# A change to a kernel

A Trainium2 kernel in Tile for eight cores. Each change is traced through the code before it is run; then its result is given, and at the end why.

## The inputs

From the reference program:

~~~python
D_MODEL = 1024
BATCH = 1
SEQ = 256
DEPTH = 2
HEAD_DIM = 64
BLOCK_Q = 128
A_HEADS = 8
A_KV_HEADS = 2
A_WINDOW = 128
B_HEADS = 8
B_KV_HEADS = 2
CMP_LEN = 32
CMP_STRIDE = 16
CMP_HIDDEN = 256
SLC_BLOCK = 64
SLC_TOPN = 8
B_WINDOW = 256
N_ATT_HEADS = A_HEADS + B_HEADS
A_Q_W = A_HEADS * HEAD_DIM
A_KV_W = A_KV_HEADS * HEAD_DIM
B_Q_W = B_HEADS * HEAD_DIM
B_KV_W = B_KV_HEADS * HEAD_DIM
N_GATES = 3 * B_HEADS
IN_SPLITS = (A_Q_W, A_KV_W, A_KV_W, B_Q_W, B_KV_W, B_KV_W, B_KV_W, B_KV_W, B_KV_W, B_KV_W, N_GATES)
IN_PROJ_W = sum(IN_SPLITS)
ATT_W = N_ATT_HEADS * HEAD_DIM
GMLP_W = D_MODEL
GMLP_GROUPS = 8
GMLP_CHUNK = 128
D_FF = 2816
N_EXPERTS = 8
TOP_K = 2
D_FF_EXPERT = 3584
MOE_BLOCK = 256
DN_ALPHA = (2.0 * DEPTH) ** 0.25
DN_BETA = (8.0 * DEPTH) ** -0.25
LN_EPS = 1e-5
N_EVEN = (DEPTH + 1) // 2
N_ODD = DEPTH // 2
kernel_name = 'hybrid_swa_nsa_gmlp_moe_deepnorm'
~~~

The reference program's inputs, by name, type and shape, before any split over the cores:

~~~text
x: bfloat16 [1, 256, 1024]
att_w_in: bfloat16 [1, 1024, 2072]
att_sinks: bfloat16 [1, 8]
cmp_pe_k: bfloat16 [1, 32, 64]
cmp_wk1: bfloat16 [1, 2048, 256]
cmp_wk2: bfloat16 [1, 256, 64]
cmp_pe_v: bfloat16 [1, 32, 64]
cmp_wv1: bfloat16 [1, 2048, 256]
cmp_wv2: bfloat16 [1, 256, 64]
att_w_o: bfloat16 [1, 1024, 1024]
ffn_w_gate: bfloat16 [1, 1024, 2816]
ffn_w_up: bfloat16 [1, 1024, 2816]
ffn_w_down: bfloat16 [1, 2816, 1024]
gmlp_w_in: bfloat16 [1, 1024, 2048]
gmlp_ln_g: bfloat16 [1, 1024]
gmlp_ln_b: bfloat16 [1, 1024]
gmlp_w_s: bfloat16 [1, 8, 128, 128]
gmlp_b_s: bfloat16 [1, 8, 128]
gmlp_w_out: bfloat16 [1, 1024, 1024]
moe_w_router: bfloat16 [1, 1024, 8]
moe_w_gate: bfloat16 [1, 8, 1024, 3584]
moe_w_up: bfloat16 [1, 8, 1024, 3584]
moe_w_down: bfloat16 [1, 8, 3584, 1024]
ln_g: bfloat16 [2, 2, 1024]
ln_b: bfloat16 [2, 2, 1024]
~~~

## The kernel

This version passes the check below. Lines that stand in the diff are not repeated here, as marked.

~~~python
import numpy as np
from concourse import mybir
import concourse.bass as bass
F32 = mybir.dt.float32
BF16 = mybir.dt.bfloat16
U32 = mybir.dt.uint32
ACT = mybir.ActivationFunctionType
ALU = mybir.AluOpType
AX = mybir.AxisListType
SYNC = mybir.DependencyInfo(mybir.DependencyClass.Sync, mybir.DependencyReason.DATA)
NOSYNC = mybir.DependencyInfo(mybir.DependencyClass.NoSync, mybir.DependencyReason.DATA)
GROUPS = [list(range(8))]
CORES = ("core_a", "core_b", "hbm")
ALPHA = float((2.0 * 2) ** 0.25)
EPS = 1e-5
# ... lines 16 to 22 stand in the diff
        "ffn_w_down": (None, CORES, None),
        "gmlp_ln_g": (None, CORES),
        "gmlp_ln_b": (None, CORES),
        "gmlp_w_s": (None, CORES, None, None),
        "gmlp_b_s": (None, CORES, None),
        "gmlp_w_out": (None, CORES, None),
        "moe_w_gate": (None, CORES, None, None),
        "moe_w_up": (None, CORES, None, None),
        "moe_w_down": (None, CORES, None, None),
    }
def _tables():
    bf = mybir.dt.np(BF16) if hasattr(mybir.dt, "np") else None
    import ml_dtypes
    bf = ml_dtypes.bfloat16
    q = np.arange(128)[:, None]
    k = np.arange(128)[None, :]
    diag = np.where(k <= q, q - k, BIG)
    off_a = np.where(k > q, 128 + q - k, BIG)
    off_b = 128 + q - k
    w = np.arange(16)[None, :]
    cmps = []
    for j in range(2):
        d = (j * 128 + q) - (16 * w + 31)
        cmps.append(np.where((d >= 0) & (w < 15), d, BIG))
    dist = np.concatenate([off_a, diag, off_b, diag] + cmps, axis=1).astype(np.float32)
    ident = np.eye(128, dtype=np.float32)
    upper = (np.arange(128)[:, None] < np.arange(128)[None, :]).astype(np.float32)
    ones = np.ones((128, 128), np.float32)
    avg = np.full((128, 128), 1.0 / 1024, np.float32)
    iota = np.broadcast_to(np.arange(256, dtype=np.float32)[None, :], (128, 256))
    tril_t = (np.arange(128)[:, None] <= np.arange(128)[None, :]).astype(np.float32)
    cb = np.concatenate([ident, upper, ones, avg, iota, tril_t, dist], axis=1).astype(bf)
    n = np.arange(1, 17, dtype=np.float32)
    slopes = (2.0 ** (-8.0 * n / 16)).astype(np.float32)
    per_core = np.zeros((8, 128, 8), np.float32)
    t = np.arange(128)
    for c in range(8):
        per_core[c, :, 0] = -slopes[c]
        per_core[c, :, 1] = -slopes[8 + c]
        per_core[c, :, 2] = c
        per_core[c, :, 3] = (t >= 31)
        per_core[c, :, 4] = 1.0
        per_core[c, :, 5] = EPS
    return cb, per_core
def kernel(tc, ins, outs):
    nc = tc.nc
    out = outs[0]
    TE, VE, SE, GP, SP = nc.tensor, nc.vector, nc.scalar, nc.gpsimd, nc.sync
    cb_np, pc_np = _tables()
    cb_d = nc.inline_tensor(cb_np, name="cb_table")
    pc_d = nc.inline_tensor(pc_np, name="pc_table")
    NCB = cb_np.shape[1]
    pid = nc.partition_id()
    grp = pid // 4
    import contextlib
    stack = contextlib.ExitStack()
    perm = stack.enter_context(tc.tile_pool(name="perm", bufs=1))
    psum = stack.enter_context(tc.tile_pool(name="psum", bufs=1, space=bass.MemoryType.PSUM))
    xch = stack.enter_context(tc.tile_pool(name="xch", bufs=1))
    def T(pool, shape, dt, name, **kw):
        return pool.tile(shape, dt, name=name, tag=kw.pop("tag", name), **kw)
    def bank(name, shape=(128, 512), dt=F32, tag="b1", bufs=8):
        return psum.tile(list(shape), dt, name=name, tag=tag, bufs=bufs)
    def quad(name):
        return [bank(f"{name}{q}", (128, 2, 256)) for q in range(4)]
    cb = T(perm, [128, NCB], BF16, "cb")
    ident = cb[:, 0:128]
    upper = cb[:, 128:256]
    ones = cb[:, 256:384]
    avg = cb[:, 384:512]
    iota = cb[:, 512:768]
    trilT = cb[:, 768:896]
    dist0 = 896
    pc = T(perm, [128, 8], F32, "pc")
    nslA, nslB, pidf = pc[:, 0:1], pc[:, 1:2], pc[:, 2:3]
    epst = pc[:, 5:6]
    wg = T(perm, [128, 8, 3584], BF16, "wg")
    wu0 = T(perm, [128, 8, 2048], BF16, "wu0")
    early = tc.tile_pool(name="early", bufs=1)
    E = early.__enter__()
    fpool = tc.tile_pool(name="fpool", bufs=1, side="right")
    Fp = fpool.__enter__()
    x_sb = T(E, [128, 2, 1024], BF16, "x_sb")
    xin = ins["x"][0].rearrange("(j p) d -> p j d", j=2)
    for j in range(2):
        SP.dma_start(out=x_sb[:, j], in_=xin[:, j])
    SE.dma_start(out=cb[:], in_=cb_d[:, :])
    SE.dma_start(out=pc[:], in_=pc_d[bass.ds(pid, 1), :, :].rearrange("o p f -> p (o f)"))
    vec = T(E, [98, 128], BF16, "vec")
    SE.dma_start(out=vec[0:32], in_=ins["ln_g"].rearrange("l i (c f) -> (l i c) f", f=128))
    SE.dma_start(out=vec[32:64], in_=ins["ln_b"].rearrange("l i (c f) -> (l i c) f", f=128))
    SE.dma_start(out=vec[64:80], in_=ins["cmp_pe_k"][0].rearrange("(m two) h -> m (two h)", two=2))
    SE.dma_start(out=vec[80:96], in_=ins["cmp_pe_v"][0].rearrange("(m two) h -> m (two h)", two=2))
    SE.dma_start(out=vec[96:97], in_=ins["gmlp_ln_g"][:, :])
    SE.dma_start(out=vec[97:98], in_=ins["gmlp_ln_b"][:, :])
    w_in = T(E, [128, 8, 643], BF16, "w_in")
# ... lines 119 to 130 stand in the diff
    wload(576, 1920, 64, grp * 64)
# ... lines 132 to 145 stand in the diff
    fg = T(Fp, [128, 8, 352], BF16, "fg")
    fu = T(Fp, [128, 8, 352], BF16, "fu")
    fd = T(Fp, [128, 3, 1024], BF16, "fd")
    SP.dma_start(out=fg[:], in_=ins["ffn_w_gate"][0].rearrange("(k p) n -> p k n", p=128))
    SP.dma_start(out=fu[:], in_=ins["ffn_w_up"][0].rearrange("(k p) n -> p k n", p=128))
    SP.dma_start(out=fd[:, 0:2], in_=ins["ffn_w_down"][0, 0:256].rearrange("(k p) n -> p k n", p=128))
    SP.dma_start(out=fd[0:96, 2], in_=ins["ffn_w_down"][0, 256:352])
    gw = T(Fp, [128, 8, 256], BF16, "gw")
    gsrc = ins["gmlp_w_in"][0].rearrange("(k p) n -> p k n", p=128)
    SP.dma_start(out=gw[:, :, 0:128], in_=gsrc[:, :, bass.ds(pid * 128, 128)])
    SP.dma_start(out=gw[:, :, 128:256], in_=gsrc[:, :, bass.ds(pid * 128 + 1024, 128)])
    gwo = T(Fp, [128, 1024], BF16, "gwo")
    SP.dma_start(out=gwo[:], in_=ins["gmlp_w_out"][0])
    w_s = T(E, [128, 128], BF16, "w_s")
    SP.dma_start(out=w_s[:], in_=ins["gmlp_w_s"][0, 0])
    bs_row = T(E, [1, 128], BF16, "bs_row")
    SP.dma_start(out=bs_row[:], in_=ins["gmlp_b_s"][0])
    lb_row = T(E, [1, 128], BF16, "lb_row")
    SP.dma_start(out=lb_row[:], in_=ins["gmlp_ln_b"][:, :])
# ... lines 165 to 182 stand in the diff
    TE.transpose(vps[:, 0:98], vec[:], ident[0:98, 0:98])
    vecT = T(perm, [128, 98], F32, "vecT")
    VE.tensor_copy(vecT[:], vps[:, 0:98])
    def ln_gb(l, i):
        o = (l * 2 + i) * 8
        return vecT[:, o : o + 8], vecT[:, 32 + o : 32 + o + 8]
    peK, peV = vecT[:, 64:80], vecT[:, 80:96]
    glnG, glnB = vecT[:, 96:97], vecT[:, 97:98]
    xT = T(E, [128, 8, 2, 128], BF16, "xT")
    for j in range(2):
        tp = bank(f"xtp{j}", (128, 8, 128), BF16)
        for c in range(8):
            TE.transpose(tp[:, c], x_sb[:, j, c * 128 : (c + 1) * 128], ident)
        if j == 0:
            VE.tensor_copy(xT[:, :, j], tp[:])
        else:
            SE.copy(xT[:, :, j], tp[:])
# ... lines 200 to 233 stand in the diff
        for h in range(2):
            rows = slice(0, 64) if h == 0 else slice(64, 128)
            src = lo if h == 0 else hi
            for half in range(2):
                v = src[:, 16 * half : 16 * half + 240].rearrange("p (w m two) -> p m w two", w=15, two=2)[:, :, :, h]
                VE.tensor_tensor(
                    dst[rows, half * 8 : half * 8 + 8],
                    v,
# ... lines 242 to 255 stand in the diff
    sW = T(E, [128, 2, 256], F32, "sW")
    sS = T(E, [128, 2, 256], F32, "sS")
    sC = T(E, [128, 2, 15], F32, "sC")
    eA = T(E, [128, 2, 256], BF16, "eA")
    eW = T(E, [128, 2, 256], BF16, "eW")
    eS = T(E, [128, 2, 256], BF16, "eS")
    eC = T(E, [128, 2, 15], BF16, "eC")
    def scores(name, lo, q_rows, kt):
        ps = bank(name, (128, 2, 256))
        rows = slice(q_rows, q_rows + 64)
        mm(ps[:, 0, 128:256], qT[rows, 0:128], kt[rows, 0:128])
        mm(ps[:, 1], qT[rows, 128:256], kt[rows, 0:256])
        return ps
    def soft(ps, s, e, bias, col, init):
        for j in range(2):
            sl = slice(128, 256) if j == 0 else slice(0, 256)
            VE.tensor_tensor_reduce(
                s[:, j, sl], ps[:, j, sl], bias[:, sl], -1.0, init, ALU.add, ALU.min, negm[:, col + j : col + j + 1]
            )
        for j in range(2):
            sl = slice(128, 256) if j == 0 else slice(0, 256)
            SE.activation(
# ... lines 278 to 335 stand in the diff
        mm(ps[:, 1], e[:, 1, 0:128], dg[:, col + 1])
        mm(ps[:, 2], e[:, 1, 128:256], dg[:, col + 1])
# ... lines 338 to 346 stand in the diff
    ptC = T(E, [15, 2, 128], BF16, "ptC_sb")
    VE.tensor_copy(ptC[:], psc[0:15])
    pot = bank("pot", (128, 2, 128))
    pot2 = bank("pot2", (128, 2, 128))
    mm(pot[0:64, 0], vv[:, 0, 0:64], ptA[:, 0])
    mm(pot[0:64, 1], vv[:, 0, 0:64], ptA[:, 1], stop=False)
    mm(pot[0:64, 1], vv[:, 1, 0:64], ptA[:, 2], start=False)
    for j in range(2):
        seq = []
        for off, pt in ((64, ptS), (128, ptW)):
            if j == 0:
                seq.append((vv[:, 0, off : off + 64], pt[:, 0]))
            else:
                seq.append((vv[:, 0, off : off + 64], pt[:, 1]))
                seq.append((vv[:, 1, off : off + 64], pt[:, 2]))
        seq.append((vcm[:], ptC[:, j]))
        for n, (l, r) in enumerate(seq):
            mm(pot2[64:128, j], l, r, start=n == 0, stop=n == len(seq) - 1)
# ... lines 365 to 380 stand in the diff
        d = T(xch, [128, 8, 256], BF16, name + "_d", tag="rcv", bufs=2)
        with tc.collective(replica_groups=GROUPS, shared_outs=[d[:]], sems=1) as cc:
            inc = cc.remote_dma_broadcast_einops(
                d[:], snd[:].rearrange("p s c t -> p (s c t)"), remote_sem=cc.sems[0], rearrange="R p (S f) -> S p R f"
# ... lines 385 to 397 stand in the diff
            mm(ps[:], ident, d[:, r], start=r == 0, stop=r == 7)
        ps3 = ps[:].rearrange("p (c t) -> p c t", t=32)
        zz = T(perm, [128, 8, 2, 32], BF16, name + "_zz", tag="ln_zz")
        VE.scalar_tensor_tensor(zz[:, :, 0], res, ALPHA, ps3, ALU.mult, ALU.add)
        SE.activation(zz[:, :, 1], zz[:, :, 0], ACT.Square)
        z = T(perm, [128, 8, 32], F32, name + "_z", tag="ln_z")
        VE.scalar_tensor_tensor(z[:], res, ALPHA, ps3, ALU.mult, ALU.add)
        st = bank(name + "_st", (128, 64))
        for c in range(8):
            mm(st[:], avg, zz[:, c].rearrange("p a t -> p (a t)"), start=c == 0, stop=c == 7)
        m2 = T(perm, [128, 32], F32, name + "_m2", tag="ln_m2")
        SE.activation(m2[:], st[:, 0:32], ACT.Square)
        g, b = ln_gb(l, i)
        zc = T(perm, [128, 8, 32], F32, name + "_zc", tag="ln_zc")
        VE.tensor_tensor(zc[:], z[:], st[:, 0:32].unsqueeze(1).to_broadcast([128, 8, 32]), ALU.subtract)
        var = T(perm, [128, 32], F32, name + "_var", tag="ln_var")
        VE.tensor_tensor(var[:], st[:, 32:64], m2[:], ALU.subtract)
        VE.tensor_scalar(var[:], var[:], 0.0, EPS, ALU.max, ALU.add)
        std = T(perm, [128, 32], F32, name + "_std", tag="ln_std")
        SE.activation(std[:], var[:], ACT.Sqrt)
# ... lines 418 to 439 stand in the diff
    VE.tensor_tensor(wsT[:], wst[:], trilT, ALU.mult)
    prs = bank("prs", (128, 128))
    mm(prs[0:1], ones[:, 0:1], wsT[:])
    rs_row = T(E, [1, 128], BF16, "rs_row")
    rs_lo = T(E, [1, 128], BF16, "rs_lo")
    rs_f = T(E, [1, 128], F32, "rs_f")
    VE.tensor_copy(rs_f[:], prs[0:1])
    VE.tensor_copy(rs_row[:], rs_f[:])
    VE.tensor_tensor(rs_lo[:], rs_f[:], rs_row[:], ALU.subtract)
    pB = bank("pB", (128, 128))
    mm(pB[:], lb_row[:], rs_row[:], stop=False)
    mm(pB[:], lb_row[:], rs_lo[:], start=False, stop=False)
    mm(pB[:], ones[0:1, :], bs_row[:], start=False)
    gB = T(perm, [128, 128], F32, "gB")
    VE.tensor_copy(gB[:], pB[:])
    early.__exit__(None, None, None)
    dpool = tc.tile_pool(name="dpool", bufs=1, reuse_waits="tile")
    D = dpool.__enter__()
# ... lines 458 to 464 stand in the diff
    hT = T(Fp, [128, 3, 256], BF16, "hT")
    for f in range(3):
        n = 128 if f < 2 else 96
        ps = bank(f"ffn{f}", (128, 2, 256))
        for a, w in enumerate((fg, fu)):
            for k in range(8):
                mm(ps[0:n, a], w[:, k, f * 128 : f * 128 + n], cols(xg1, k), start=k == 0, stop=k == 7)
        sg = T(Fp, [128, 256], BF16, f"sg{f}", tag="sg", bufs=2)
        SE.activation(sg[0:n], ps[0:n, 0], ACT.Silu)
        VE.tensor_tensor(hT[0:n, f], ps[0:n, 1], sg[0:n], ALU.mult)
    def emit_ffd(c, o):
# ... lines 476 to 484 stand in the diff
            mm(pgv[:, j], cols(xg2, k, j), gw[:, k, 128:256], start=k == 0, stop=k == 7)
    pgu = bank("pgu", (128, 256))
    for k in range(8):
        mm(pgu[:], gw[:, k, 0:128], cols(xg2, k), start=k == 0, stop=k == 7)
    gv = T(Fp, [128, 2, 128], F32, "gv")
    vst = T(Fp, [128, 4], F32, "vst")
# ... lines 491 to 497 stand in the diff
    vall = T(Fp, [128, 8, 4], F32, "vall")
# ... lines 499 to 504 stand in the diff
    gvar = T(Fp, [128, 2], F32, "gvar")
    VE.tensor_tensor(gvar[:], vs4[:, 0:2], vs4[:, 0:2], ALU.mult)
    VE.tensor_tensor(gvar[:], vs4[:, 2:4], gvar[:], ALU.subtract)
# ... lines 508 to 514 stand in the diff
        VE.tensor_scalar(vh[:, j], gv[:, j], vs4[:, j : j + 1], grs[:, j : j + 1], ALU.subtract, ALU.mult)
        mm(pm[:, j], vh[:, j], wsT[:])
    zT = T(Fp, [128, 2, 128], BF16, "zT")
    mx = T(Fp, [128, 2, 128], F32, "mx")
    for j in range(2):
# ... lines 520 to 536 stand in the diff
            mm(plg[:, j], cols(xg3, c, j), wr[:, c], start=c == 0, stop=c == 7)
    lg = T(M, [128, 2, 8], F32, "lg")
    VE.tensor_copy(lg[:], plg[:])
    x3t = T(xch, [128, 2, 1024], BF16, "x3t", tag="snd", bufs=1)
    for j in range(2):
        tp = bank(f"x3tp{j}", (128, 1024), BF16)
        for c in range(8):
            TE.transpose(tp[:, c * 128 : (c + 1) * 128], cols(xg3, c, j), ident)
        SE.copy(x3t[:, j], tp[:])
    top = T(M, [128, 2, 8], F32, "top")
    tix = T(M, [128, 2, 8], U32, "tix")
    for j in range(2):
        VE.max(top[:, j], lg[:, j])
        VE.max_index(tix[:, j], top[:, j], lg[:, j])
    tif = T(M, [128, 2, 2], F32, "tif")
    VE.tensor_copy(tif[:], tix[:, :, 0:2])
    hot = T(M, [128, 2, 2], F32, "hot")
    VE.tensor_scalar(hot[:], tif[:], pidf, None, ALU.is_equal)
    gg = T(M, [128, 2, 2], F32, "gg")
    dlt = T(M, [128, 2], F32, "dlt")
    VE.tensor_tensor(dlt[:], top[:, :, 1], top[:, :, 0], ALU.subtract)
    SE.activation(dlt[:], dlt[:], ACT.Tanh, scale=0.5)
    VE.tensor_scalar(gg[:, :, 0], dlt[:], -0.5, 0.5, ALU.mult, ALU.add)
    VE.tensor_scalar(gg[:, :, 1], dlt[:], 0.5, 0.5, ALU.mult, ALU.add)
    VE.tensor_tensor(gg[:], gg[:], hot[:], ALU.mult)
    gate = T(M, [128, 2], F32, "gate")
    VE.tensor_tensor(gate[:], gg[:, :, 0], gg[:, :, 1], ALU.add)
    sel = T(M, [128, 2], F32, "sel")
    VE.tensor_tensor(sel[:], hot[:, :, 0], hot[:, :, 1], ALU.add)
    selb = T(M, [128, 2], BF16, "selb")
    VE.tensor_copy(selb[:], sel[:])
    ppos = bank("ppos", (128, 4))
    mm(ppos[:, 0:1], upper, selb[:, 0:1])
    mm(ppos[:, 1:2], upper, selb[:, 1:2], stop=False)
    mm(ppos[:, 1:2], ones, selb[:, 0:1], start=False)
    pos = T(M, [128, 2], F32, "pos")
    VE.tensor_copy(pos[:], ppos[:, 0:2])
    P = T(M, [128, 2, CAP], BF16, "P")
    PG = T(M, [128, 2, CAP], BF16, "PG")
    for j in range(2):
        VE.tensor_scalar(P[:, j], iota[:, 0:CAP], pos[:, j : j + 1], sel[:, j : j + 1], ALU.is_equal, ALU.mult)
    for j in range(2):
        VE.tensor_scalar(PG[:, j], iota[:, 0:CAP], pos[:, j : j + 1], gate[:, j : j + 1], ALU.is_equal, ALU.mult)
    xgT = T(M, [128, 8, CAP], BF16, "xgT")
    for h in range(2):
        pgt = bank(f"pgt{h}", (128, 4, 128))
        for c in range(4):
            for j in range(2):
                cc_ = h * 4 + c
                mm(pgt[:, c, 0:CAP], x3t[:, j, cc_ * 128 : (cc_ + 1) * 128], P[:, j], start=j == 0, stop=j == 1)
        (VE.tensor_copy if h == 0 else SE.copy)(xgT[:, h * 4 : h * 4 + 4], pgt[:, :, 0:CAP])
    hE = T(M, [128, 28, CAP], BF16, "hE")
    py = [bank(f"py{h}", (128, 4, 128)) for h in range(2)]
    for q in range(7):
        pg_ = bank(f"mg{q}", (128, 4, 128))
        pu_ = bank(f"mu{q}", (128, 4, 128))
        for f4 in range(4):
            f = q * 4 + f4
            for k in range(8):
                mm(pg_[:, f4, 0:CAP], wg[:, k, f * 128 : (f + 1) * 128], xgT[:, k], start=k == 0, stop=k == 7)
            for k in range(8):
                mm(pu_[:, f4, 0:CAP], wu_(k, f), xgT[:, k], start=k == 0, stop=k == 7)
        sgE = T(M, [128, 4, CAP], BF16, f"sgE{q}", tag="sgE", bufs=2)
        SE.activation(sgE[:], pg_[:, :, 0:CAP], ACT.Silu)
        VE.tensor_tensor(hE[:, q * 4 : q * 4 + 4], pu_[:, :, 0:CAP], sgE[:], ALU.mult)
    for c in range(8):
        for f in range(28):
            mm(py[c // 4][:, c % 4, 0:CAP], wd[:, f, c * 128 : (c + 1) * 128], hE[:, f], start=f == 0, stop=f == 27)
    pst = bank("pst", (128, 2, 128), BF16)
    for j in range(2):
        TE.transpose(pst[0:CAP, j], PG[:, j], ident)
    Sg = T(M, [CAP, 2, 128], BF16, "Sg")
    VE.tensor_copy(Sg[:], pst[0:CAP])
    yT = T(M, [128, 8, CAP], BF16, "yT")
    VE.tensor_copy(yT[:, 0:4], py[0][:, :, 0:CAP])
    SE.copy(yT[:, 4:8], py[1][:, :, 0:CAP])
    pyt = bank("pyt", (128, 1024), BF16)
    for c in range(8):
        TE.transpose(pyt[0:CAP, c * 128 : (c + 1) * 128], yT[:, c], ident)
    yR = T(M, [CAP, 1024], BF16, "yR")
# ... lines 617 to 624 stand in the diff
        TE.transpose(pot4[q * 32 : (q + 1) * 32, h * 128 : (h + 1) * 128], x4b[:, :, c], ident)
    orow = T(M, [128, 256], BF16, "orow")
    VE.tensor_copy(orow[:], pot4[:])
    oall = gather_cols(orow[:], "oall")
    orr = out[0].rearrange("(r t) (q f) -> q t r f", t=32, q=4)
    for q in range(4):
        (SP, SE)[q % 2].dma_start(out=orr[q], in_=oall[q * 32 : (q + 1) * 32])
    mpool.__exit__(None, None, None)
    dpool.__exit__(None, None, None)
    stack.close()
def sinkf_pos(nc, T, E, VE, sinkf):
    s = T(E, [128, 1], F32, "sinkp")
    VE.tensor_scalar(s[:], sinkf[:], -1.0, None, ALU.mult)
    return s[:]
~~~

## The check

Each version is built for the chip and then run in the instruction-level simulator with its race detector on. The run must end, and the outputs must be finite and agree with the reference within bounds. A version can fail by a data race, a semaphore race, a deadlock, NaN or inf, wrong values, a read of memory that it has not written, or a refusal by the build. The simulator fills memory that was never written with NaN and refuses most reads of bytes that still belong to an earlier tile. Tile gives a tile its slot at its first write; tiles of one tag take their slots in the order in which the code first writes them, while other ready work may be reordered; a deadlock over slots is found when the kernel is built. The race detector takes semaphore waits and drains, with what follows from them, as order. Queue order serves between TensorE's matmuls and transposes, except in the row-tile case below; on another engine it does not order a compute instruction's write after an earlier compute instruction's read, whatever the distance. It also counts as data races, when nothing orders them, two engines on one PSUM bank and 32-partition quadrant, reads included; two matmuls from different row tiles of one tiling mode into one bank and quadrant; and two Pool instructions in which different Q7 cores both read or both write the same 16 partitions, the cores being counted from each operand's start partition. A wait on an engine's compute instruction covers its earlier compute instructions. Most reads of SBUF or PSUM bytes last written under another tensor's name are refused, padding included.

## Change 1, to the kernel above

~~~diff
--- before.py
+++ after.py
@@ -16,7 +16,12 @@
 BIG = 1e30
 CAP = 96
 def input_shard_spec():
+    quarter = ("core_b", "hbm")
     return {
+        "cmp_wk1": (None, None, quarter),
+        "cmp_wv1": (None, None, quarter),
+        "cmp_wk2": (None, quarter, None),
+        "cmp_wv2": (None, quarter, None),
         "att_sinks": (None, CORES),
         "ffn_w_gate": (None, None, CORES),
         "ffn_w_up": (None, None, CORES),
@@ -119,12 +124,18 @@
     wsrc = ins["att_w_in"][0].rearrange("(k p) n -> p k n", p=128)
     def wload(dst, src_off, width, dyn):
         SP.dma_start(out=w_in[:, :, dst : dst + width], in_=wsrc[:, :, bass.ds(dyn + src_off, width)])
-    wload(0, 0, 64, pid * 64)
-    wload(64, 768, 64, pid * 64)
-    wload(128, 512, 64, grp * 64)
-    wload(192, 1536, 64, grp * 64)
-    wload(256, 1408, 64, grp * 64)
-    wload(320, 1280, 64, grp * 64)
+    cw1 = T(E, [128, 2, 16, 64], BF16, "cw1")
+    cw2 = T(E, [128, 64], BF16, "cw2")
+    SE.dma_start(out=cw2[0:64], in_=ins["cmp_wk2"][0])
+    SE.dma_start(out=cw2[64:128], in_=ins["cmp_wv2"][0])
+    wload(0, 1408, 64, grp * 64)
+    wload(64, 1280, 64, grp * 64)
+    wload(128, 0, 64, pid * 64)
+    wload(192, 768, 64, pid * 64)
+    wload(256, 512, 64, grp * 64)
+    wload(320, 1536, 64, grp * 64)
+    SP.dma_start(out=cw1[:, 0], in_=ins["cmp_wk1"][0].rearrange("(m p) h -> p m h", p=128))
+    SP.dma_start(out=cw1[:, 1], in_=ins["cmp_wv1"][0].rearrange("(m p) h -> p m h", p=128))
     wload(384, 1792, 64, grp * 64)
     wload(448, 640, 64, grp * 64)
     wload(512, 1664, 64, grp * 64)
@@ -132,14 +143,6 @@
     wload(640, 2048, 3, pid * 3)
     sink = T(E, [128, 1], BF16, "sink")
     SE.dma_start(out=sink[:], in_=ins["att_sinks"][0:1, 0:1].to_broadcast([128, 1]))
-    cw1k = T(E, [128, 16, 256], BF16, "cw1k")
-    cw1v = T(E, [128, 16, 256], BF16, "cw1v")
-    cw2k = T(E, [128, 2, 64], BF16, "cw2k")
-    cw2v = T(E, [128, 2, 64], BF16, "cw2v")
-    SP.dma_start(out=cw1k[:], in_=ins["cmp_wk1"][0].rearrange("(m p) h -> p m h", p=128))
-    SP.dma_start(out=cw1v[:], in_=ins["cmp_wv1"][0].rearrange("(m p) h -> p m h", p=128))
-    SE.dma_start(out=cw2k[:], in_=ins["cmp_wk2"][0].rearrange("(m p) h -> p m h", p=128))
-    SE.dma_start(out=cw2v[:], in_=ins["cmp_wv2"][0].rearrange("(m p) h -> p m h", p=128))
     wo = T(E, [128, 1024], BF16, "wo")
     SP.dma_start(out=wo[0:64], in_=ins["att_w_o"][0, bass.ds(pid * 64, 64)])
     SP.dma_start(out=wo[64:128], in_=ins["att_w_o"][0, bass.ds(pid * 64 + 512, 64)])
@@ -165,18 +168,24 @@
     wr = T(perm, [128, 8, 8], BF16, "wr")
     SP.dma_start(out=wr[:], in_=ins["moe_w_router"][0].rearrange("(k p) n -> p k n", p=128))
     pf_prev = []
-    def pf_dma(dst, src):
-        d = SP.dma_start(out=dst, in_=src)
-        if len(pf_prev) >= 2:
-            tc.add_manual_dep(d.ins, pf_prev[-2].ins.name, SYNC, reason="load window")
-        pf_prev.append(d)
+    pf_todo = []
+    def pf(n, after=None):
+        for i in range(min(n, len(pf_todo))):
+            dst, src = pf_todo.pop(0)
+            d = SP.dma_start(out=dst, in_=src)
+            if i == 0 and after is not None:
+                tc.add_manual_dep(d.ins, after.ins.name, SYNC, reason="keep the queue clear for the exchange")
+            if len(pf_prev) >= 2:
+                tc.add_manual_dep(d.ins, pf_prev[-2].ins.name, SYNC, reason="load window")
+            pf_prev.append(d)
     mg = ins["moe_w_gate"][0, 0].rearrange("(k p) n -> p k n", p=128)
     mu = ins["moe_w_up"][0, 0].rearrange("(k p) n -> p k n", p=128)
     for f in range(14):
         sl = slice(f * 256, (f + 1) * 256)
-        pf_dma(wg[:, :, sl], mg[:, :, sl])
+        pf_todo.append((wg[:, :, sl], mg[:, :, sl]))
         if f < 8:
-            pf_dma(wu0[:, :, sl], mu[:, :, sl])
+            pf_todo.append((wu0[:, :, sl], mu[:, :, sl]))
+    pf(2)
     def mm(o, l, r, start=True, stop=True, **kw):
         return TE.matmul(o, lhsT=l, rhs=r, start=start, stop=stop, **kw)
     vps = bank("vps", (128, 128), BF16)
@@ -200,34 +209,23 @@
     xTf = xT[:].rearrange("p c j t -> p c (j t)")
     xres = T(perm, [128, 8, 32], F32, "xres")
     VE.tensor_copy(xres[:], xTf[:, :, bass.ds(pid * 32, 32)])
-    pqk = bank("pqk")
+    pcv = [bank(f"pcv{h}", (128, 256)) for h in range(2)]
     for k in range(8):
-        mm(pqk[:, 0:256], w_in[:, k, 0:128], xTf[:, k], start=k == 0, stop=k == 7)
+        mm(pcv[0][:], w_in[:, k, 0:128], xTf[:, k], start=k == 0, stop=k == 7)
     for k in range(8):
-        mm(pqk[:, 256:512], w_in[:, k, 128:256], xTf[:, k], start=k == 0, stop=k == 7)
+        mm(pcv[1][0:64], w_in[:, k, 64:128], xTf[:, k], start=k == 0, stop=k == 7)
+    for k in range(8):
+        mm(pcv[1][64:128], w_in[:, k, 0:64], xTf[:, k], start=k == 0, stop=k == 7)
+    pq = bank("pq", (128, 256))
+    pk = bank("pk", (128, 256))
+    for k in range(8):
+        mm(pq[:], w_in[:, k, 128:256], xTf[:, k], start=k == 0, stop=k == 7)
+    for k in range(8):
+        mm(pk[:], w_in[:, k, 256:384], xTf[:, k], start=k == 0, stop=k == 7)
     qT = T(E, [128, 256], BF16, "qT")
     kT = T(E, [128, 256], BF16, "kT")
-    SE.mul(qT[:], pqk[:, 0:256], 0.125)
-    VE.tensor_copy(kT[:], pqk[:, 256:512])
-    pv = bank("pv", (128, 2, 195))
-    for j in range(2):
-        for k in range(8):
-            mm(pv[:, j], xT[:, k, j], w_in[:, k, 448:643], start=k == 0, stop=k == 7)
-    vv = T(E, [128, 2, 192], BF16, "vv")
-    SE.copy(vv[:], pv[:, :, 0:192])
-    gt = T(E, [128, 2, 3], F32, "gt")
-    SE.activation(gt[:], pv[:, :, 192:195], ACT.Tanh, scale=0.5)
-    VE.tensor_scalar(gt[:], gt[:], 0.5, 0.5, ALU.mult, ALU.add)
-    pkc = bank("pkc")
-    for k in range(8):
-        mm(pkc[:, 0:256], w_in[:, k, 320:448], xTf[:, k], start=k == 0, stop=k == 7)
-    for k in range(8):
-        mm(pkc[:, 256:512], w_in[:, k, 256:384], xTf[:, k], start=k == 0, stop=k == 7)
-    pvc = bank("pvc", (128, 256))
-    for k in range(8):
-        mm(pvc[64:128], w_in[:, k, 256:320], xTf[:, k], start=k == 0, stop=k == 7)
-    kwT = T(E, [128, 256], BF16, "kwT")
-    SE.copy(kwT[64:128], pkc[64:128, 0:256])
+    SE.mul(qT[:], pq[:], 0.125)
+    SE.copy(kT[:], pk[:])
     winK = T(E, [128, 16, 15], BF16, "winK")
     winV = T(E, [128, 16, 15], BF16, "winV")
     def windows(dst, pe, lo, hi):
@@ -242,14 +240,53 @@
                     pe[rows, half * 8 : half * 8 + 8].unsqueeze(2).to_broadcast([64, 8, 15]),
                     ALU.add,
                 )
-    windows(winK, peK, pkc[0:64, 0:256], pkc[64:128, 256:512])
-    windows(winV, peV, pkc[0:64, 256:512], pvc[64:128])
+    windows(winK, peK, pcv[1][0:64], pcv[0][64:128])
+    windows(winV, peV, pcv[0][0:64], pcv[1][64:128])
     biasA = T(E, [128, 256], F32, "biasA")
     biasB = T(E, [128, 288], F32, "biasB")
     VE.tensor_scalar(biasA[:], cb[:, dist0 : dist0 + 256], nslA, None, ALU.mult)
     VE.tensor_scalar(biasB[:], cb[:, dist0 + 256 : dist0 + 544], nslB, None, ALU.mult)
     sinkf = T(E, [128, 1], F32, "sinkf")
     VE.tensor_scalar(sinkf[:], sink[:], -1.0, None, ALU.mult)
+    hk = bank("hk", (128, 15))
+    for b, win in enumerate((winK, winV)):
+        for m in range(16):
+            mm(hk[64 * b : 64 * b + 64], cw1[:, b, m], win[:, m], start=m == 0, stop=m == 15)
+    hkb = T(E, [128, 15], BF16, "hkb")
+    hx = T(E, [128, 3, 15], F32, "hx")
+    SE.activation(hx[:, 0], hk[:], ACT.Square)
+    VE.tensor_scalar(hx[:, 0], hx[:, 0], 0.044715, 1.0, ALU.mult, ALU.add)
+    VE.tensor_tensor(hx[:, 1], hx[:, 0], hk[:], ALU.mult)
+    SE.activation(hx[:, 2], hx[:, 1], ACT.Tanh, scale=0.7978845608028654)
+    VE.tensor_scalar(hx[:, 2], hx[:, 2], 0.5, 0.5, ALU.mult, ALU.add)
+    VE.tensor_tensor(hkb[:], hx[:, 2], hk[:], ALU.mult)
+    pc2 = bank("pc2", (128, 2, 15))
+    for b in range(2):
+        mm(pc2[64:128, b], cw2[64 * b : 64 * b + 64], hkb[64 * b : 64 * b + 64])
+    csend = T(E, [128, 2, 15], F32, "csend")
+    GP.memset(csend[0:64], 0.0)
+    VE.tensor_copy(csend[64:128], pc2[64:128])
+    crecv = T(E, [128, 8, 30], F32, "crecv")
+    with tc.collective(replica_groups=GROUPS, shared_outs=[crecv[:]], sems=1) as cc:
+        inc = cc.remote_dma_broadcast_einops(
+            crecv[:], csend[:].rearrange("p a w -> p (a w)"), remote_sem=cc.sems[0], repeat="R p f -> S p R f"
+        )
+        cc.wait_inc(cc.sems[0], inc, acquire=[crecv[:]])
+    pv = bank("pv", (128, 2, 195))
+    for j in range(2):
+        for k in range(8):
+            mm(pv[:, j], xT[:, k, j], w_in[:, k, 448:643], start=k == 0, stop=k == 7)
+    vv = T(E, [128, 2, 192], BF16, "vv")
+    SE.copy(vv[:], pv[:, :, 0:192])
+    gt = T(E, [128, 2, 3], F32, "gt")
+    SE.activation(gt[:], pv[:, :, 192:195], ACT.Tanh, scale=0.5)
+    VE.tensor_scalar(gt[:], gt[:], 0.5, 0.5, ALU.mult, ALU.add)
+    VE.tensor_tensor(gt[:, :, 0], gt[:, :, 0], pc[:, 3:5], ALU.mult)
+    pkw = bank("pkw", (128, 256))
+    for k in range(8):
+        mm(pkw[64:128], w_in[:, k, 384:448], xTf[:, k], start=k == 0, stop=k == 7)
+    kwT = T(E, [128, 256], BF16, "kwT")
+    SE.copy(kwT[64:128], pkw[64:128])
     negm = T(E, [128, 8], F32, "negm")
     den = T(E, [128, 8], F32, "den")
     sA = T(E, [128, 2, 256], F32, "sA")
@@ -278,58 +315,15 @@
                 e[:, j, sl], s[:, j, sl], ACT.Exp, scale=-1.0, bias=negm[:, col + j : col + j + 1],
                 accum_out=den[:, col + j : col + j + 1],
             )
-    psA = scores("psA", 0, 0, kT)
-    soft(psA, sA, eA, biasA, 0, sinkf[:])
-    psS = scores("psS", 0, 64, kT)
-    soft(psS, sS, eS, biasB, 4, 3e38)
-    psW = scores("psW", 0, 64, kwT)
-    soft(psW, sW, eW, biasB, 2, 3e38)
-    hk = bank("hk", (128, 2, 2, 15))
-    for b, (win, w1) in enumerate(((winK, cw1k), (winV, cw1v))):
-        for hh in range(2):
-            for m in range(16):
-                mm(hk[:, b, hh], w1[:, m, hh * 128 : (hh + 1) * 128], win[:, m], start=m == 0, stop=m == 15)
-    hkb = T(E, [128, 2, 2, 15], BF16, "hkb")
-    hx = T(E, [128, 3, 60], F32, "hx")
-    hkf = hk[:].rearrange("p a b w -> p (a b w)")
-    SE.activation(hx[:, 0], hkf, ACT.Square)
-    VE.tensor_scalar(hx[:, 0], hx[:, 0], 0.044715, 1.0, ALU.mult, ALU.add)
-    VE.tensor_tensor(hx[:, 1], hx[:, 0], hkf, ALU.mult)
-    SE.activation(hx[:, 2], hx[:, 1], ACT.Tanh, scale=0.7978845608028654)
-    VE.tensor_scalar(hx[:, 2], hx[:, 2], 0.5, 0.5, ALU.mult, ALU.add)
-    VE.tensor_tensor(hkb[:].rearrange("p a b w -> p (a b w)"), hx[:, 2], hkf, ALU.mult)
-    pc2 = bank("pc2", (128, 128))
-    for m in range(2):
-        mm(pc2[64:128, 0:15], cw2k[:, m], hkb[:, 0, m], start=m == 0, stop=m == 1)
-    kcT = T(E, [128, 15], BF16, "kcT")
-    VE.tensor_copy(kcT[64:128], pc2[64:128, 0:15])
-    pc3 = bank("pc3", (128, 128))
-    for m in range(2):
-        mm(pc3[0:15, 0:64], hkb[:, 1, m], cw2v[:, m], start=m == 0, stop=m == 1)
-    vcm = T(E, [15, 64], BF16, "vcm")
-    VE.tensor_copy(vcm[:], pc3[0:15, 0:64])
-    psC = bank("psC", (128, 2, 15))
-    for j in range(2):
-        mm(psC[:, j], qT[64:128, j * 128 : (j + 1) * 128], kcT[64:128])
-        VE.tensor_tensor_reduce(
-            sC[:, j], psC[:, j], biasB[:, 256 + 16 * j : 271 + 16 * j], -1.0, 3e38, ALU.add, ALU.min, negm[:, 6 + j : 7 + j]
-        )
-        SE.activation(
-            eC[:, j], sC[:, j], ACT.Exp, scale=-1.0, bias=negm[:, 6 + j : 7 + j], accum_out=den[:, 6 + j : 7 + j]
-        )
+    rr = T(E, [128, 8], F32, "rr")
+    dg = T(E, [128, 8, 128], BF16, "dg")
     esk = T(E, [128, 2], F32, "esk")
-    SE.activation(esk[:], negm[:, 0:2], ACT.Exp, bias=sink[:] if False else sinkf_pos(nc, T, E, VE, sinkf), scale=1.0)
-    rr = T(E, [128, 8], F32, "rr")
-    VE.tensor_tensor(den[:, 0:2], den[:, 0:2], esk[:], ALU.add)
-    VE.reciprocal(rr[:, 0:6], den[:, 0:6])
-    VE.tensor_tensor(rr[:, 4:6], rr[:, 4:6], gt[:, :, 1], ALU.mult)
-    VE.tensor_tensor(rr[:, 2:4], rr[:, 2:4], gt[:, :, 2], ALU.mult)
-    VE.reciprocal(rr[:, 6:8], den[:, 6:8])
-    VE.tensor_tensor(rr[:, 6:8], rr[:, 6:8], gt[:, :, 0], ALU.mult)
-    VE.tensor_tensor(rr[:, 6:8], rr[:, 6:8], pc[:, 3:5], ALU.mult)
-    dg = T(E, [128, 8, 128], BF16, "dg")
-    for i in range(8):
-        VE.tensor_scalar(dg[:, i], ident, rr[:, i : i + 1], None, ALU.mult)
+    def diags(col, gate=None):
+        VE.reciprocal(rr[:, col : col + 2], den[:, col : col + 2])
+        if gate is not None:
+            VE.tensor_tensor(rr[:, col : col + 2], rr[:, col : col + 2], gate, ALU.mult)
+        for i in (col, col + 1):
+            VE.tensor_scalar(dg[:, i], ident, rr[:, i : i + 1], None, ALU.mult)
     def ptrans(name, e, col, eng):
         ps = bank(name, (128, 3, 128))
         mm(ps[:, 0], e[:, 0, 128:256], dg[:, col])
@@ -338,9 +332,39 @@
         t = T(E, [128, 3, 128], BF16, name + "_sb")
         eng(t[:], ps[:])
         return t
+    psA = scores("psA", 0, 0, kT)
+    psS = scores("psS", 0, 64, kT)
+    psW = scores("psW", 0, 64, kwT)
+    soft(psA, sA, eA, biasA, 0, sinkf[:])
+    soft(psS, sS, eS, biasB, 4, 3e38)
+    soft(psW, sW, eW, biasB, 2, 3e38)
+    SE.activation(esk[:], negm[:, 0:2], ACT.Exp, bias=sinkf_pos(nc, T, E, VE, sinkf), scale=1.0)
+    VE.tensor_tensor(den[:, 0:2], den[:, 0:2], esk[:], ALU.add)
+    diags(0)
     ptA = ptrans("ptA", eA, 0, SE.copy)
+    diags(4, gt[:, :, 1])
     ptS = ptrans("ptS", eS, 4, VE.tensor_copy)
+    diags(2, gt[:, :, 2])
     ptW = ptrans("ptW", eW, 2, SE.copy)
+    mine = crecv[64:128, bass.ds(grp * 4, 4), :].rearrange("p r f -> p f r")
+    csum = T(E, [128, 30], F32, "csum")
+    VE.tensor_reduce(csum[64:128], mine, AX.X, ALU.add)
+    kcT = T(E, [128, 30], BF16, "kcT")
+    VE.tensor_copy(kcT[64:128], csum[64:128])
+    psC = bank("psC", (128, 2, 15))
+    pvt = bank("pvt", (128, 128), BF16)
+    TE.transpose(pvt[0:15, 0:64], kcT[64:128, 15:30], ident[64:128, 64:128])
+    vcm = T(E, [15, 64], BF16, "vcm")
+    for j in range(2):
+        mm(psC[:, j], qT[64:128, j * 128 : (j + 1) * 128], kcT[64:128, 0:15])
+        VE.tensor_tensor_reduce(
+            sC[:, j], psC[:, j], biasB[:, 256 + 16 * j : 271 + 16 * j], -1.0, 3e38, ALU.add, ALU.min, negm[:, 6 + j : 7 + j]
+        )
+        SE.activation(
+            eC[:, j], sC[:, j], ACT.Exp, scale=-1.0, bias=negm[:, 6 + j : 7 + j], accum_out=den[:, 6 + j : 7 + j]
+        )
+    VE.tensor_copy(vcm[:], pvt[0:15, 0:64])
+    diags(6, gt[:, :, 0])
     psc = bank("ptC", (128, 2, 128))
     for j in range(2):
         mm(psc[0:15, j], eC[:, j], dg[:, 6 + j])
@@ -365,16 +389,17 @@
     oT = T(E, [128, 2, 128], BF16, "oT")
     VE.tensor_copy(oT[0:64], pot[0:64])
     SE.copy(oT[64:128], pot2[64:128])
+    d3_last = [None]
     dmy = T(perm, [128, 2], F32, "dmy")
     def preload(func, after):
         SE.activation(dmy[:, 0:1], after, func, scale=0.0)
-    def exchange_rows(emit, name, pre=None):
+    def exchange_rows(emit, name, npf):
         snd = T(xch, [128, 8, 8, 32], BF16, name + "_s", tag="snd", bufs=1)
         for q, ps in enumerate(quad(name)):
             emit(2 * q, ps[:, 0])
             emit(2 * q + 1, ps[:, 1])
             for h, cp in enumerate((VE.tensor_copy, SE.copy)):
-                cp(
+                last = cp(
                     snd[:, 4 * h : 4 * h + 4, 2 * q : 2 * q + 2, :],
                     ps[:, :, 128 * h : 128 * h + 128].rearrange("p c (s t) -> p s c t", t=32),
                 )
@@ -385,13 +410,24 @@
             )
             cc.wait_inc(cc.sems[0], inc, acquire=[d[:]])
         preload(ACT.Sqrt, snd[:, 4, 7, 0:1])
+        pf(npf, last)
+        d3_last[:] = [last]
         return d
-    def gather_cols(src, name):
+    def gather_cols(src, name, npf=0, after=None):
         g = T(xch, [128, 8, 256], BF16, name, tag="rcv", bufs=2)
         with tc.collective(replica_groups=GROUPS, shared_outs=[g[:]], sems=1) as cc:
             inc = cc.remote_dma_broadcast_einops(g[:], src, remote_sem=cc.sems[0], repeat="R p f -> S p R f")
             cc.wait_inc(cc.sems[0], inc, acquire=[g[:]])
+        pf(npf, after)
         return g
+    def newton_rstd(std, var, shape, name):
+        r0 = T(perm, list(shape), F32, name + "_r0", tag=f"ln_r0{shape[1]}")
+        q = T(perm, list(shape), F32, name + "_q", tag=f"ln_q{shape[1]}")
+        VE.reciprocal(r0[:], std[:])
+        VE.scalar_tensor_tensor(q[:], r0[:], -0.5, r0[:], ALU.mult, ALU.mult)
+        VE.tensor_tensor(q[:], q[:], var[:], ALU.mult)
+        VE.scalar_tensor_tensor(r0[:], q[:], 1.5, r0[:], ALU.add, ALU.mult)
+        return r0
     def add_norm(d, res, l, i, name, pre=None, last=False):
         ps = bank(name + "_sum", (128, 256))
         for r in range(8):
@@ -418,22 +454,21 @@
         if pre is not None:
             preload(pre, std[:, 0:1])
         zg = T(perm, [128, 8, 32], F32, name + "_zg", tag="ln_zg")
-        VE.tensor_tensor(zg[:], zc[:], g.unsqueeze(2).to_broadcast([128, 8, 32]), ALU.mult)
-        rstd = T(perm, [128, 32], F32, name + "_rstd", tag="ln_rstd")
-        VE.reciprocal(rstd[:], std[:])
+        GP.tensor_tensor(zg[:], zc[:], g.unsqueeze(2).to_broadcast([128, 8, 32]), ALU.mult)
+        rstd = newton_rstd(std, var, (128, 32), name)
         zn = T(perm, [128, 8, 32], F32, name + "_zn", tag="ln_zc")
         VE.tensor_tensor(zn[:], zg[:], rstd[:].unsqueeze(1).to_broadcast([128, 8, 32]), ALU.mult)
         xb = T(perm, [128, 32, 8], BF16, name + "_xb", tag="ln_xb")
-        VE.tensor_tensor(xb[:].rearrange("p t c -> p c t"), zn[:], b.unsqueeze(2).to_broadcast([128, 8, 32]), ALU.add)
+        xop = VE.tensor_tensor(xb[:].rearrange("p t c -> p c t"), zn[:], b.unsqueeze(2).to_broadcast([128, 8, 32]), ALU.add)
         xf = None
         if not last:
             xf = T(perm, [128, 8, 32], F32, name + "_xf", tag="ln_xf", bufs=2)
             GP.tensor_tensor(xf[:], zn[:], b.unsqueeze(2).to_broadcast([128, 8, 32]), ALU.add)
-        return xb, xf
+        return xb, xf, xop
     oTf = oT[:].rearrange("p j t -> p (j t)")
-    d1 = exchange_rows(lambda c, o: mm(o, wo[:, c * 128 : (c + 1) * 128], oTf), "mix1")
-    x1b, x1f = add_norm(d1, xres[:], 0, 0, "ln1", pre=ACT.Silu)
-    xg1 = gather_cols(x1b[:].rearrange("p t c -> p (t c)"), "xg1")
+    d1 = exchange_rows(lambda c, o: mm(o, wo[:, c * 128 : (c + 1) * 128], oTf), "mix1", 3)
+    x1b, x1f, xo1 = add_norm(d1, xres[:], 0, 0, "ln1", pre=ACT.Silu)
+    xg1 = gather_cols(x1b[:].rearrange("p t c -> p (t c)"), "xg1", 0)
     wst = bank("wst", (128, 128), BF16)
     TE.transpose(wst[:], w_s[:], ident)
     wsT = T(perm, [128, 128], BF16, "wsT")
@@ -458,7 +493,8 @@
     wd = T(D, [128, 28, 1024], BF16, "wd")
     md = ins["moe_w_down"][0, 0].rearrange("(f p) n -> p f n", p=128)
     for f in range(14):
-        pf_dma(wd[:, 2 * f : 2 * f + 2], md[:, 2 * f : 2 * f + 2])
+        pf_todo.append((wd[:, 2 * f : 2 * f + 2], md[:, 2 * f : 2 * f + 2]))
+    pf(6, xo1)
     def cols(g, k, j=None):
         v = g[:].rearrange("p r (t c) -> p (r t) c", c=8)
         return v[:, :, k] if j is None else v[:, j * 128 : (j + 1) * 128, k]
@@ -476,9 +512,9 @@
         for f in range(3):
             n = 128 if f < 2 else 96
             mm(o, fd[0:n, f, c * 128 : (c + 1) * 128], hT[0:n, f], start=f == 0, stop=f == 2)
-    d2 = exchange_rows(emit_ffd, "ffn")
-    x2b, x2f = add_norm(d2, x1f[:], 0, 1, "ln2", pre=ACT.Gelu_apprx_tanh)
-    xg2 = gather_cols(x2b[:].rearrange("p t c -> p (t c)"), "xg2")
+    d2 = exchange_rows(emit_ffd, "ffn", 3)
+    x2b, x2f, xo2 = add_norm(d2, x1f[:], 0, 1, "ln2", pre=ACT.Gelu_apprx_tanh)
+    xg2 = gather_cols(x2b[:].rearrange("p t c -> p (t c)"), "xg2", 2, xo2)
     pgv = bank("pgv", (128, 2, 128))
     for j in range(2):
         for k in range(8):
@@ -491,7 +527,7 @@
     gsq = T(Fp, [128, 2, 128], F32, "gsq")
     for j in range(2):
         SE.activation(gv[:, j], pgv[:, j], ACT.Gelu_apprx_tanh, accum_out=vst[:, j : j + 1])
-        VE.tensor_tensor_reduce(gsq[:, j], gv[:, j], gv[:, j], 1.0, 0.0, ALU.mult, ALU.add, vst[:, 2 + j : 3 + j])
+        gop = VE.tensor_tensor_reduce(gsq[:, j], gv[:, j], gv[:, j], 1.0, 0.0, ALU.mult, ALU.add, vst[:, 2 + j : 3 + j])
     gu = T(Fp, [128, 2, 128], F32, "gu")
     SE.activation(gu[:].rearrange("p j t -> p (j t)"), pgu[:], ACT.Gelu_apprx_tanh)
     preload(ACT.Sqrt, gu[:, 1, 0:1])
@@ -499,6 +535,7 @@
     with tc.collective(replica_groups=GROUPS, shared_outs=[vall[:]], sems=1) as cc:
         inc = cc.remote_dma_broadcast_einops(vall[:], vst[:], remote_sem=cc.sems[0], repeat="R p f -> S p R f")
         cc.wait_inc(cc.sems[0], inc, acquire=[vall[:]])
+    pf(3, gop)
     vs4 = T(Fp, [128, 4], F32, "vs4")
     VE.tensor_reduce(vs4[:], vall[:].rearrange("p r f -> p f r"), AX.X, ALU.add)
     VE.tensor_scalar(vs4[:], vs4[:], 1.0 / 1024, None, ALU.mult)
@@ -508,7 +545,7 @@
     VE.tensor_scalar(gvar[:], gvar[:], 0.0, EPS, ALU.max, ALU.add)
     grs = T(Fp, [128, 2], F32, "grs")
     SE.activation(grs[:], gvar[:], ACT.Sqrt)
-    VE.reciprocal(grs[:], grs[:])
+    grs = newton_rstd(grs, gvar, (128, 2), "gmlp")
     vh = T(Fp, [128, 2, 128], BF16, "vh")
     pm = bank("pm", (128, 2, 128))
     for j in range(2):
@@ -520,17 +557,19 @@
         VE.scalar_tensor_tensor(mx[:, j], pm[:, j], glnG, gB[:], ALU.mult, ALU.add)
         VE.tensor_tensor(zT[:, j], mx[:, j], gu[:, j], ALU.mult)
     zTf = zT[:].rearrange("p j t -> p (j t)")
-    d3 = exchange_rows(lambda c, o: mm(o, gwo[:, c * 128 : (c + 1) * 128], zTf), "mix2")
+    d3 = exchange_rows(lambda c, o: mm(o, gwo[:, c * 128 : (c + 1) * 128], zTf), "mix2", 0)
     fpool.__exit__(None, None, None)
     mpool = tc.tile_pool(name="mpool", bufs=1, side="right", reuse_waits="tile")
     M = mpool.__enter__()
     wu1 = T(M, [128, 8, 1536], BF16, "wu1")
     for f in range(8, 14):
-        pf_dma(wu1[:, :, (f - 8) * 256 : (f - 7) * 256], mu[:, :, f * 256 : (f + 1) * 256])
+        pf_todo.insert(f - 8, (wu1[:, :, (f - 8) * 256 : (f - 7) * 256], mu[:, :, f * 256 : (f + 1) * 256]))
+    pf(3, d3_last[0])
     def wu_(k, f):
         return wu0[:, k, f * 128 : (f + 1) * 128] if f < 16 else wu1[:, k, (f - 16) * 128 : (f - 15) * 128]
-    x3b, x3f = add_norm(d3, x2f[:], 1, 0, "ln3", pre=ACT.Silu)
+    x3b, x3f, xo3 = add_norm(d3, x2f[:], 1, 0, "ln3", pre=ACT.Silu)
     xg3 = gather_cols(x3b[:].rearrange("p t c -> p (t c)"), "xg3")
+    pf(100, xo3)
     plg = bank("plg", (128, 2, 8))
     for j in range(2):
         for c in range(8):
@@ -617,8 +656,8 @@
     VE.tensor_copy(yR[:, 0:512], pyt[0:CAP, 0:512])
     SE.copy(yR[:, 512:1024], pyt[0:CAP, 512:1024])
     Sgf = Sg[:].rearrange("p j t -> p (j t)")
-    d4 = exchange_rows(lambda c, o: mm(o, yR[:, c * 128 : (c + 1) * 128], Sgf), "moe")
-    x4b, _ = add_norm(d4, x3f[:], 1, 1, "ln4", last=True)
+    d4 = exchange_rows(lambda c, o: mm(o, yR[:, c * 128 : (c + 1) * 128], Sgf), "moe", 0)
+    x4b, _, _ = add_norm(d4, x3f[:], 1, 1, "ln4", last=True)
     pot4 = bank("pot4", (128, 256), BF16)
     for c in range(8):
         q, h = c // 2, c % 2
~~~

### Trace

1. Hunks in order.
   - Shard spec: the four `cmp_*` weights are split over `("core_b", "hbm")`.
   - Loads: `cw1` [128,2,16,64] and `cw2` [128,64] replace the four full weights; the `w_in` columns are reordered.
   - Prefetch: `pf_dma` becomes the list `pf_todo` with `pf(n, after)`.
   - Projections: banks `pcv0`, `pcv1`, `pq`, `pk` replace `pqk`, `pkc`, `pvc`; `windows` takes new sources.
   - Compression moves earlier: `hk`, `pc2`, `csend`, and a new collective into `crecv` with one semaphore; `pv` and `pkw` follow.
   - Attention: `diags` works on column pairs; `csum`, `kcT`, `pvt` and `vcm` come from `crecv`.
   - Exchanges: `npf` and `after` arguments; `newton_rstd`; `zg` moves to GpSimd; `add_norm` returns three values.
   - MoE loads: `wd` is appended to the list, `wu1` is inserted at its front, and `pf(100, xo3)` drains it.

2. Weight slices. The hidden width 256 over four cores is 64, so `cw1[:, 0]` takes (m p) h as [128,16,64], and `cw2[0:64]` takes [64,64]. Both halves of `cw2` and both b of `cw1` have a DMA before use. The shapes agree. With `grp = pid // 4`, ranks 4·grp to 4·grp+3 hold one group's partial sums, which is what `bass.ds(grp * 4, 4)` selects.

3. Do the reordered columns still reach the right consumer? Columns 0–63 come from offset 1408 (compressed V) and 64–127 from 1280 (compressed K). `pcv[0]` therefore has V on partitions 0–63 and K on 64–127. `pcv[1][0:64]` uses columns 64–127, K; `pcv[1][64:128]` uses 0–63, V. `windows(winK, peK, pcv[1][0:64], pcv[0][64:128])` receives K twice, and winV receives V twice. Columns 128–255 are the two queries, 256–383 the two keys, and 384–447 the window key read by `pkw`. All agree.

4. Accumulation flags in `pcv[1]`. Two groups share the bank, on partitions 0–63 and 64–127. The Trainium skill's PSUM page says `first_mm` clears the bank only on the quadrants written, so quadrants 0–1 and 2–3 are independent. Both groups contract over 128 rows, so both use the full row span. No row tile differs here.

5. `hk`. For b=0 the output is partitions 0–63, for b=1 it is 64–127, each with m=0 start and m=15 stop. Again K=128 and disjoint quadrants. `winK` and `winV` cover all 128 partitions through rows 0–63 and 64–127 of `windows`. The Gelu chain runs on [128,15] throughout and writes `hkb` fully.

6. `pc2`. The lines are `for b in range(2): mm(pc2[64:128, b], cw2[64 * b : 64 * b + 64], hkb[64 * b : 64 * b + 64])`.
   - b=0: stationary and moving operands start at partition 0 with 64 rows; output is partitions 64–127, columns 0–14 of the bank. Tile position is (0, 64).
   - b=1: operands start at partition 64 with 64 rows; output is partitions 64–127, columns 15–29 of the same bank. Tile position is (64, 64).
   
   The two matmuls have the same 64×64 size, hence one tiling mode, but sit on different row tiles. Their outputs meet in the same bank on quadrants 2 and 3.

7. Question: does anything order the second behind the first? Both read `hkb`, produced by the single `VE.tensor_tensor(hkb[:], ...)`, so they become ready together. The second also needs the DMA into `cw2[64:128]`, whose semaphore says nothing of the first matmul. No instruction reads `pc2` between them; its only reader, `VE.tensor_copy(csend[64:128], pc2[64:128])`, follows both. What remains is TensorE queue order. The PSUM page states that different row tiles may not access one bank at the same time and that software must order them, with status 1004 or silently wrong sums measured; the check also excludes row tiles from queue order. Disjoint columns do not help, since the rule is bank and quadrant. This stays open as an unordered pair on every run, since the program places no wait between them.

8. Could the scheduler put enough between them to matter? Any independent TensorE work placed between would still carry no wait on the first matmul's completion. A wait made for other reasons would have to come from an engine that had itself waited for b=0, and the only consumer of `pc2` is later than both. The finding stands.

9. The other new 64-row matmuls. `scores` uses one row range per bank (`psA` at 0, `psS` and `psW` at 64). `psC` takes both j at rows 64–127. `pvt` has its own bank, a single transpose with rows 64–127 and identity `ident[64:128, 64:128]`, [64,64]. None pairs two row tiles in one bank.

10. `csend` and the collective. `GP.memset(csend[0:64], 0.0)` and the copy to 64–127 write all 128 partitions before the broadcast reads them. `crecv` is [128,8,30], the block is 30 elements, and the wait acquires `crecv`. `csum` and `kcT` are written and read only on 64–127. `vcm` gets 15 rows from `pvt[0:15, 0:64]`. All are written under their own names.

11. Bank rotation, by first write: `vps`, `xtp0`, `xtp1`, `pcv0`, `pcv1`, `pq`, `pk`, `hk` fill eight; `pc2` takes vps's slot, `pv` and `pkw` the transposes', then `psA`, `psS`, `psW`, `ptA`, `ptS`. Each earlier holder has readers already issued that depend on nothing later: for `psA` the readers of `pcv0` are the windows ops. `ptW` takes pc2's slot after the csend copy. No cycle appears.

12. Prefetch. 22 entries: 2, 3, 0, then 6, 3, 2, 3 give 19; with 14 `wd` and 6 `wu1` inserted in front, `pf(3)` and `pf(100)` empty the list. Every weight is loaded, and the `after` instructions all precede the DMA in the code, so no wait points forward.

13. `newton_rstd`: r0 = 1/std, q = −0.5·r0²·var, r0·(q+1.5), a correct Newton step. Tags differ by width 32 and 2. `GP.tensor_tensor` for `zg` has SBUF operands only, which GpSimd may read. `gt[:, :, 0]` times `pc[:, 3:5]` replaces the removed multiply of `rr[:, 6:8]`.

14. Weighing. The arithmetic, the load order and the slots close. The one fault is in step 6: two matmuls on row tiles 0 and 64 into one bank and two quadrants, with nothing but queue order between them. It is met in every core, before the first collective. The forecast is a data race reported at `pc2`.

Verdict before the run: it fails with a data race (chance of passing: 5 in 100).

### Result

The version failed with a data race.

~~~text
concourse.bass_interp.WorkerRaceCondition: Worker process crashed during simulation: 1 (exit code 1), 2 (exit code 1), 3 (exit code 1), 4 (exit code 1), 5 (exit code 1), 6 (exit code 1), 7 (exit code 1), 8 (exit code 1)
Worker 1 raised bass_rust.PsumBankConflict: PSUM bank conflict (core 0): PE WRITE(pc2_309) and the earlier PE WRITE(pc2_309) both use PSUM bank 0, partitions 64-95, and nothing orders them: the earlier instruction is PE instruction #180 and engine PE is only synchronized with PE instructions through #178. PSUM collision: two Tensor Engine matmuls from different row tiles (stationary operands at SBUF partitions 0 and 64, tiling mode 64x64) write the same PSUM bank quadrant (partitions 64-127 and 64-127) without ordering. The PE array runs different row tiles of one tiling mode concurrently; on  [cut]
Prior Instruction I-310 :  PE Matmult wait:S[DVE_88]>=19 out=[dt.float32@pc2_309_set+1920:[[30, 64], [1, 15]]] in=[dt.bfloat16@hkb_301_set:[[15, 64], [1, 15]], dt.bfloat16@cw2_134_set:[[64, 64], [1, 64]]] start_tensor_calc=True stop_tensor_calc=True tile_size=(64, 64) tile_position=(0, 64) ldweights=False  layer=timed_kernel
Current Instruction I-311 :  PE Matmult out=[dt.float32@pc2_309_set+1935:[[30, 64], [1, 15]]] in=[dt.bfloat16@hkb_301_set+960:[[15, 64], [1, 15]], dt.bfloat16@cw2_134_set+4096:[[64, 64], [1, 64]]] start_tensor_calc=True stop_tensor_calc=True tile_size=(64, 64) tile_position=(64, 64) ldweights=False  update:S[PE_88]+=2 layer=timed_kernel
Prior Instruction Traceback:
File "kernel.py", line 265, in kernel
mm(pc2[64:128, b], cw2[64 * b : 64 * b + 64], hkb[64 * b : 64 * b + 64])
File "kernel.py", line 190, in mm
return TE.matmul(o, lhsT=l, rhs=r, start=start, stop=stop, **kw)
~~~

## Trying a fix

Steps 6 and 7 found this fault. The message's prior I-310 and current I-311 are `pc2`'s b=0 and b=1 matmuls, 64x64 tiles at (0, 64) and (64, 64), both in bank 0. A separate bank for each row tile is what the repair must supply.

~~~diff
--- before.py
+++ after.py
@@ -261,10 +261,11 @@
     VE.tensor_scalar(hx[:, 2], hx[:, 2], 0.5, 0.5, ALU.mult, ALU.add)
     VE.tensor_tensor(hkb[:], hx[:, 2], hk[:], ALU.mult)
-    pc2 = bank("pc2", (128, 2, 15))
+    pc2 = [bank(f"pc2{b}", (128, 15)) for b in range(2)]
     for b in range(2):
-        mm(pc2[64:128, b], cw2[64 * b : 64 * b + 64], hkb[64 * b : 64 * b + 64])
+        mm(pc2[b][64:128], cw2[64 * b : 64 * b + 64], hkb[64 * b : 64 * b + 64])
     csend = T(E, [128, 2, 15], F32, "csend")
     GP.memset(csend[0:64], 0.0)
-    VE.tensor_copy(csend[64:128], pc2[64:128])
+    for b in range(2):
+        VE.tensor_copy(csend[64:128, b], pc2[b][64:128])
     crecv = T(E, [128, 8, 30], F32, "crecv")
     with tc.collective(replica_groups=GROUPS, shared_outs=[crecv[:]], sems=1) as cc:
~~~

Two live PSUM tiles never share a bank, so the two row tiles may run together. The two copies fill the same 30 columns of `csend`. One more tile joins the rotation of eight; the second takes a slot whose transposes are already consumed, and later holders move by one without a visible cycle. The remaining risk is a second fault behind this one, in the new collective or the delayed loads. Chance of passing: 82 in 100.

The patched version passed the check.

The run confirms that separate banks clear the reported conflict and that the rest of the change passes in the simulator; the patched version was not run on a chip. The patch cures the fault and adds no wait between the matmuls. It gives up no part of the change, at the price of one more tile in the PSUM rotation of eight and a second copy into `csend`. Separate banks were not the only possible repair, as the try has it: a wait that orders the second matmul after the first would also meet the rule. No other printed place needs the same mending.

## Why change 1 failed

The deciding rule is in the check's statement and on the Trainium skill's PSUM page: matmuls from different row tiles of one tiling mode may not write one bank and quadrant unordered, and TensorE queue order does not serve there.

Before the change, both matmuls into `pc2` contracted over 128 rows, so they shared one row tile, and the V product had its own bank `pc3`.

A chip would be harmed too: that page reports measured error 1004 for such writes at 4 or more fp32 columns, and each matmul here writes 15.

The trace in hindsight. The forecast was right, by the real cause. Step 6 decided it, and step 7 closed the escape through queue order. The message bears out both, and its "PSUM bank 0" fits step 11, where `pc2` takes the slot of `vps`.

Recounted: the prefetch calls take 2, 3, 0, 6, 3, 2 and 3, which is 19 of 22. Adding 14 `wd` and 6 `wu1` leaves 23; `pf(3)` takes three and `pf(100)` the other 20.

Step 8 reached the right end by an incomplete reason: by the check's statement a wait on a later TensorE instruction covers b=0 as well, so an order could have come without any reader of `pc2`; the message shows that none came. The patched version keeps the column order, prefetch, collective and `newton_rstd` of steps 3, 10, 12 and 13, and its pass shows no fault in them in the simulator, though no run tested any of them alone.

To carry over. When a change packs small matmuls onto different partition ranges of their operands, compute each one's row tile from the operands' start partition and check that outputs from different row tiles of one tiling mode sharing a bank and quadrant are ordered by a wait or an explicit drain, or given separate PSUM tiles.
